# A change to a kernel

A Trainium2 kernel in Tile. Each change is traced through the code before it is run; then its result is given, and at the end why.

## The inputs

From the reference program:

~~~python
D_MODEL = 1024
BATCH = 1
SEQ = 512
DEPTH = 2
GRID_W = 64
N_MIXERS = 4
GROUP_WIDTH = D_MODEL // N_MIXERS
HEAD_DIM = 64
Q_BLOCK = 128
EPS = 1e-6
NA_HEADS = GROUP_WIDTH // HEAD_DIM
NA_WIN_ROWS = 8
NA_WIN_COLS = 16
DIFF_HEADS = GROUP_WIDTH // HEAD_DIM
DIFF_QK_DIM = HEAD_DIM // 2
DIFF_V_DIM = HEAD_DIM
GQA_HEADS = GROUP_WIDTH // HEAD_DIM
GQA_KV_HEADS = GQA_HEADS // 2
ROPE_THETA = 10000.0
MLA_HEADS = GROUP_WIDTH // HEAD_DIM
MLA_Q_LORA = GROUP_WIDTH
MLA_KV_LORA = GROUP_WIDTH // 2
MLA_NOPE_DIM = HEAD_DIM
MLA_ROPE_DIM = HEAD_DIM // 2
MLA_V_DIM = HEAD_DIM
D_FF = -(-8 * D_MODEL // (3 * 256)) * 256
IN_SIZES = (
    NA_HEADS * HEAD_DIM, NA_HEADS * HEAD_DIM, NA_HEADS * HEAD_DIM,
    DIFF_HEADS * 2 * DIFF_QK_DIM, DIFF_HEADS * 2 * DIFF_QK_DIM, DIFF_HEADS * DIFF_V_DIM,
    GQA_HEADS * HEAD_DIM, GQA_KV_HEADS * HEAD_DIM, GQA_KV_HEADS * HEAD_DIM,
    MLA_Q_LORA, MLA_KV_LORA, MLA_ROPE_DIM,
)
IN_WIDTH = sum(IN_SIZES)
def setup_inputs(seed: int = 0) -> dict:
    key = jax.random.key(seed)
    ks = jax.random.split(key, 21)
    def normal(k, shape, scale):
        return scale * jax.random.normal(k, shape, jnp.float32)
    def gain(k, shape):
        return 1.0 + normal(k, shape, 0.05)
    return {
        "x": normal(ks[0], (BATCH, SEQ, D_MODEL), 1.0),
        "pre_mix_norm": gain(ks[1], (DEPTH, D_MODEL)),
        "w_in": normal(ks[2], (DEPTH, D_MODEL, IN_WIDTH), D_MODEL ** -0.5),
        "na_rel_bias": normal(ks[3], (DEPTH, NA_HEADS, 2 * NA_WIN_ROWS - 1, 2 * NA_WIN_COLS - 1), 0.1),
        "diff_lambda_q1": normal(ks[4], (DEPTH, DIFF_QK_DIM), 0.1),
        "diff_lambda_k1": normal(ks[5], (DEPTH, DIFF_QK_DIM), 0.1),
        "diff_lambda_q2": normal(ks[6], (DEPTH, DIFF_QK_DIM), 0.1),
        "diff_lambda_k2": normal(ks[7], (DEPTH, DIFF_QK_DIM), 0.1),
        "diff_subln": gain(ks[8], (DEPTH, DIFF_V_DIM)),
        "gqa_q_norm": gain(ks[9], (DEPTH, HEAD_DIM)),
        "gqa_k_norm": gain(ks[10], (DEPTH, HEAD_DIM)),
        "mla_q_norm": gain(ks[11], (DEPTH, MLA_Q_LORA)),
        "mla_kv_norm": gain(ks[12], (DEPTH, MLA_KV_LORA)),
        "mla_w_uq": normal(ks[13], (DEPTH, MLA_Q_LORA, MLA_HEADS * (MLA_NOPE_DIM + MLA_ROPE_DIM)), MLA_Q_LORA ** -0.5),
        "mla_w_ukv": normal(ks[14], (DEPTH, MLA_KV_LORA, MLA_HEADS * (MLA_NOPE_DIM + MLA_V_DIM)), MLA_KV_LORA ** -0.5),
        "w_o": normal(ks[15], (DEPTH, MIX_WIDTH, D_MODEL), MIX_WIDTH ** -0.5),
        "post_mix_norm": gain(ks[16], (DEPTH, D_MODEL)),
        "pre_ffn_norm": gain(ks[17], (DEPTH, D_MODEL)),
        "ffn_w_gate_up": normal(ks[18], (DEPTH, D_MODEL, 2 * D_FF), D_MODEL ** -0.5),
        "ffn_w_down": normal(ks[19], (DEPTH, D_FF, D_MODEL), D_FF ** -0.5),
        "post_ffn_norm": gain(ks[20], (DEPTH, D_MODEL)),
    }
def setup_inputs(seed=0):
    import zlib
    import numpy as np
    out = dict(_drawn_inputs(seed))
    spreads = {}
    factors = {'na_rel_bias': 3.024,
     'diff_lambda_q2': 15.057,
     'gqa_q_norm': 8.0,
     'gqa_k_norm': 8.0,
     'mla_q_norm': 7.344,
     'mla_kv_norm': 4.343,
     'diff_lambda_q1': 2.822}
    for name, (base, spread) in spreads.items():
        noise = np.random.default_rng([zlib.crc32(name.encode()), seed]).standard_normal(out[name].shape)
        drawn = base * np.exp(spread * noise) if base else spread * noise
        out[name] = __import__('jax').numpy.asarray(drawn.astype(out[name].dtype))
    for name, factor in factors.items():
        out[name] = (out[name] * factor).astype(out[name].dtype)
    return out
~~~

## The kernel

This version passes the check below. Parts that the changes do not touch are left out, as marked.

~~~python
import math
from contextlib import ExitStack
import concourse.bass as bass
import concourse.tile as tile
from concourse import mybir
from concourse.masks import make_identity
from concourse._compat import with_exitstack
F32 = mybir.dt.float32
F32R = mybir.dt.float32r
AF = mybir.ActivationFunctionType
ALU = mybir.AluOpType
AX = mybir.AxisListType
P = 128
S = 512
D = 1024
DEPTH = 2
EPS = 1e-6
NT = S // P
ND = D // P
NF = 2816 // P
CH = 1024
ATTN_SCALE = 64 ** -0.5
DIFF_SCALE = 32 ** -0.5
MLA_SCALE = 96 ** -0.5
NA_K0 = (0, 64, 192, 256)
@with_exitstack
def encoder_kernel(
    ctx: ExitStack,
    tc: tile.TileContext,
    x, win_f, win_v, win_g, win_m, wuq, wukv, wo, wgu, wdn, nrm, natab, alibi,
    gqw, mlw, subw, lamv, cosg, sing, cosk, sink, cosq, sinq, out,
):
    nc = tc.nc
    V, A, G, PE, SP = nc.vector, nc.scalar, nc.gpsimd, nc.tensor, nc.sync
    const = ctx.enter_context(tc.tile_pool(name="const", bufs=1))
    wp = ctx.enter_context(tc.tile_pool(name="wp", bufs=1))
    gp = ctx.enter_context(tc.tile_pool(name="gp", bufs=1))
    sm = ctx.enter_context(tc.tile_pool(name="sm", bufs=1))
    ps = ctx.enter_context(tc.tile_pool(name="ps", bufs=1, space=bass.MemoryType.PSUM))
    PSB = {"mm": 3, "sc": 2, "tp": 2, "av": 1}
    def bank(tag):
        return ps.tile([P, 512], F32, name=f"ps_{tag}", tag=tag, bufs=PSB[tag])
    def small(n, tag, bufs=8):
        return sm.tile([P, n], F32, name=tag, tag=tag, bufs=bufs)
    ident = const.tile([P, P], F32, name="ident")
    make_identity(nc, ident)
    mhalf = const.tile([P, 8], F32, name="mhalf")
    V.memset(mhalf, -0.5)
    bones = const.tile([P, 2], F32, name="bones")
# ... lines 50 to 52 left out
    cosg_t = const.tile([P, NT, 64], F32, name="cosg_t")
    sing_t = const.tile([P, NT, 64], F32, name="sing_t")
    cosk_t = const.tile([P, NT, 32], F32, name="cosk_t")
    sink_t = const.tile([P, NT, 32], F32, name="sink_t")
    xs = gp.tile([P, NT, D], F32, name="xs")
    def load_norm(l, j, w):
        SP.dma_start(w, nrm[l, j])
        return w
    wcnt = [0]
    def load_w(src, n, lo_eng="v"):
        raw = wp.tile([P, CH], F32, name="raw", tag="raw", bufs=2)
        hi = wp.tile([P, CH], F32R, name="whi", tag="whi", bufs=4)
        lo = wp.tile([P, CH], F32R, name="wlo", tag="wlo", bufs=4)
        SP.dma_start(raw[:, :n], src)
        A.activation(hi[:, :n], raw[:, :n], AF.Copy)
        e = G if lo_eng == "g" else V
        e.tensor_tensor(lo[:, :n], raw[:, :n], hi[:, :n].bitcast(F32), ALU.subtract)
        return hi, lo
    def rstd_from(ss, n, inv):
        r = small(n, "rs")
        V.tensor_scalar(r, ss, inv, EPS, ALU.mult, ALU.add)
        o = small(n, "rstd")
        G.tensor_tensor(o, r, mhalf[:, :n], ALU.pow)
        return o
    def rstd_sum(ss):
        st = small(1, "sst")
        V.tensor_tensor(st, ss[:, 0:1], ss[:, 1:2], ALU.add)
        return rstd_from(st, 1, 1.0 / D)
    def split(dst_hi, dst_lo, src, scale=None):
        if scale is None:
            A.activation(dst_hi, src, AF.Copy)
            V.tensor_tensor(dst_lo, src, dst_hi.bitcast(F32), ALU.subtract)
        else:
            A.activation(dst_hi, src, AF.Copy if isinstance(scale, float) else AF.Identity, scale=scale)
            V.scalar_tensor_tensor(dst_lo, src, scale, dst_hi.bitcast(F32), ALU.mult, ALU.subtract)
    def mm3(o, lh, ll, rh, rl, start, stop):
        PE.matmul(o, lh, rh, start=start, stop=False)
        PE.matmul(o, ll, rh, start=False, stop=False)
        PE.matmul(o, lh, rl, start=False, stop=stop)
    def prenorm_tile(t, w, hT_h, hT_l, half):
        ss = small(2, "ss")
        for h in range(2):
            A.activation(half("jk"), xs[:, t, h * 512:(h + 1) * 512], AF.Square, accum_out=ss[:, h:h + 1])
        r = rstd_sum(ss)
        for g in range(2):
            sl = slice(g * 512, (g + 1) * 512)
            xn = half("xn")
            V.scalar_tensor_tensor(xn, xs[:, t, sl], r, w[:, sl], ALU.mult, ALU.mult)
            tp = bank("tp")
            for j in range(4):
                PE.transpose(tp[:, j * P:(j + 1) * P], xn[:, j * P:(j + 1) * P], ident)
            tv = tp.rearrange("p (j q) -> p j q", j=4)
            split(hT_h[:, 4 * g:4 * g + 4, t * P:(t + 1) * P],
                  hT_l[:, 4 * g:4 * g + 4, t * P:(t + 1) * P], tv)
    def postnorm_tile(t, halves, w, half):
        ss = small(2, "ss")
        for h in range(2):
            A.activation(half("jk"), halves[h], AF.Square, accum_out=ss[:, h:h + 1])
        r = rstd_sum(ss)
        for h in range(2):
            sl = slice(h * 512, (h + 1) * 512)
            u = half("u")
            V.scalar_tensor_tensor(u, halves[h], r, w[:, sl], ALU.mult, ALU.mult)
            V.tensor_tensor(xs[:, t, sl], xs[:, t, sl], u, ALU.add)
    def new_hT():
        h = gp.tile([P, ND, S], F32R, name="hT_h", tag="hT_h")
        lo = gp.tile([P, ND, S], F32R, name="hT_l", tag="hT_l")
        return h, lo
    def mixers(l, hT_h, hT_l, ap):
        done = set()
        def stk():
            return ap.tile([P, S], F32R, name="stk", tag="stk", bufs=18)
        def tmp():
            return ap.tile([P, S], F32, name="tmp", tag="tmp", bufs=2)
        def new_mix():
            return ap.tile([P, S], F32, name="mix", tag="mix", bufs=ND)
        def new_p():
            return ap.tile([P, S], F32, name="p", tag="p", bufs=6)
        def new_v(n):
            return ap.tile([P, NT, n, P], F32R, name="v", tag=f"v{n}", bufs=n // 2)
        def new_tab():
            return ap.tile([P, CH], F32, name="tab", tag="tab", bufs=2)
        def proj_feat(src):
            hi, lo = load_w(src, 1024, "g")
            o = bank("mm")
            for d in range(ND):
                sl = slice(d * P, (d + 1) * P)
                mm3(o, hi[:, sl], lo[:, sl], hT_h[:, d, :], hT_l[:, d, :], d == 0, d == ND - 1)
                if d % 2 == 1:
                    yield 1.3
            return o
        def load_tok(src, n, e="g"):
            return [load_w(src[c], 2 * n, e) for c in range(4)]
        def proj_tok(ws, n, t):
            o = bank("mm")
            for d in range(ND):
                hi, lo = ws[d // 2]
                sl = slice((d % 2) * n, (d % 2) * n + n)
                tt = slice(t * P, (t + 1) * P)
                mm3(o[:, :n], hT_h[:, d, tt], hT_l[:, d, tt], hi[:, sl], lo[:, sl], d == 0, d == ND - 1)
                if d % 2 == 1:
                    yield 1.3
            return o
        def hl(src, scale=None):
            h, lo = stk(), stk()
            split(h, lo, src, scale)
            return h, lo
        def cp(dst, src):
            SP.dma_start(dst.bitcast(F32), src.bitcast(F32))
        def put_v(vt, t, src):
            s_ = src.rearrange("p (h c) -> p h c", c=64)
            split(vt[:, t, :, 0:64], vt[:, t, :, 64:128], s_)
        def pair_q(o, scale):
            h, lo = hl(o, scale)
            qa, qb = stk(), stk()
            cp(qa[0:64, :], h[0:64, :])
            cp(qa[64:128, :], lo[0:64, :])
            cp(qb[0:64, :], h[64:128, :])
            cp(qb[64:128, :], lo[64:128, :])
            return qa, qb
        def pair_k(o):
            h, lo = hl(o)
            res = []
            for b in range(2):
                kh, kl = stk(), stk()
                for c in range(2):
                    cp(kh[c * 64:c * 64 + 64, :], h[b * 64:b * 64 + 64, :])
                    cp(kl[c * 64:c * 64 + 64, :], lo[b * 64:b * 64 + 64, :])
                res.append((kh, kl))
            return res
# ... lines 183 to 192 left out
        nlam = small(1, "nlam", 1)
        V.tensor_tensor(nlam, le[:, 1:2], le[:, 0:1], ALU.subtract)
        V.tensor_scalar(nlam, nlam, -lambda_init, None, ALU.add)
        sw = small(1, "sw", 1)
        SP.dma_start(sw, subw[l])
        V.tensor_scalar(sw, sw, 1.0 - lambda_init, None, ALU.mult)
        gw = ap.tile([P, P], F32, name="gw", tag="gw", bufs=1)
        SP.dma_start(gw, gqw[l])
        mw = small(3, "mw", 1)
        SP.dma_start(mw, mlw[l])
        vts = {}
        Q = {}
        K = {}
        def proj_stream():
            def diff_stacks(pr):
                def build(o, scale, lay, dma):
                    if dma:
                        hls = hl(o, scale)
                        res = [stk() for _ in range(4)]
                        for j in range(4):
                            for c in range(4):
                                cp(res[j][32 * c:32 * c + 32, :], hls[lay[c]][32 * j:32 * j + 32, :])
                        return res
                    res = [stk() for _ in range(4)]
                    blk = [[r_[32 * c:32 * c + 32, :] for c in range(4)] for r_ in res]
                    h1, l1 = lay.index(0), lay.index(1)
                    h2, l2 = 3 - lay[::-1].index(0), 3 - lay[::-1].index(1)
                    for j in range(4):
                        A.activation(blk[j][h1], o[32 * j:32 * j + 32, :], AF.Copy, scale=scale)
                        V.scalar_tensor_tensor(blk[j][l1], o[32 * j:32 * j + 32, :], scale, blk[j][h1].bitcast(F32),
                                               ALU.mult, ALU.subtract)
                    for j in range(4):
                        G.tensor_scalar(blk[j][h2], blk[j][h1].bitcast(F32), 1.0, 1.0, ALU.mult, ALU.mult)
                        if j % 2:
                            V.tensor_copy(blk[j][l2], blk[j][l1].bitcast(F32))
                        else:
                            A.activation(blk[j][l2], blk[j][l1].bitcast(F32), AF.Copy)
                    return res
                o = yield from proj_feat(win_f[l, 2 * pr])
                qs = build(o, DIFF_SCALE, (0, 0, 1, 1), pr > 0)
                o = yield from proj_feat(win_f[l, 2 * pr + 1])
                ks = build(o, 1.0, (0, 1, 0, 1), pr > 0)
                for hh in range(2):
                    Q["df", 2 * pr + hh] = qs[2 * hh:2 * hh + 2]
                    K["df", 2 * pr + hh] = ks[2 * hh:2 * hh + 2]
                done.add(f"df{pr}")
            ws = load_tok(win_v[l], 512, "v")
            vts["na"], vts["df"] = new_v(4), new_v(4)
            for t in range(NT):
                o = yield from proj_tok(ws, 512, t)
                put_v(vts["na"], t, o[:, 0:256])
                put_v(vts["df"], t, o[:, 256:512])
            done.add("v")
            yield from diff_stacks(0)
            yield from diff_stacks(1)
            if l == 0:
                SP.dma_start(cosk_t, cosk)
                SP.dma_start(sink_t, sink)
                SP.dma_start(cosg_t, cosg)
                SP.dma_start(sing_t, sing)
            ws = load_tok(win_m[l], 416)
            kr = tmp().rearrange("p (t c) -> p t c", t=NT)
            G.memset(kr[:, :, 0:64], 0.0)
            cn = [new_mix().rearrange("p (t c) -> p t c", t=NT) for _ in range(3)]
            for t in range(NT):
                o = yield from proj_tok(ws, 416, t)
                jk = tmp()
                ss = small(2, "mss")
                A.activation(jk[:, 0:256], o[:, 0:256], AF.Square, accum_out=ss[:, 0:1])
                A.activation(jk[:, 256:384], o[:, 256:384], AF.Square, accum_out=ss[:, 1:2])
                V.tensor_scalar(ss[:, 0:1], ss[:, 0:1], 0.5, None, ALU.mult)
                r = rstd_from(ss, 2, 1.0 / 128)
                for j in range(3):
                    V.tensor_scalar(cn[j][:, t, :], o[:, j * P:(j + 1) * P], r[:, j // 2:j // 2 + 1], None, ALU.mult)
                ks_ = small(32, "kst", 2)
                V.tensor_tensor(kr[:, t, 64:96], o[:, 384:416], cosk_t[:, t, :], ALU.mult)
                V.tensor_tensor(ks_[:, 0:16], o[:, 400:416], sink_t[:, t, 0:16], ALU.mult)
                V.tensor_tensor(ks_[:, 16:32], o[:, 384:400], sink_t[:, t, 16:32], ALU.mult)
                V.tensor_tensor(kr[:, t, 64:96], kr[:, t, 64:96], ks_, ALU.add)
            for pr in range(2):
                o = yield from proj_feat(win_f[l, 4 + 2 * pr])
                qs = pair_q(o, ATTN_SCALE)
                o = yield from proj_feat(win_f[l, 5 + 2 * pr])
                ks = pair_k(o)
                for hh in range(2):
                    Q["na", 2 * pr + hh] = qs[hh]
                    K["na", 2 * pr + hh] = ks[hh]
                done.add(f"na{pr}")
            cT = []
            for j in range(3):
                tp = bank("tp")
                for t in range(NT):
                    PE.transpose(tp[:, t * P:(t + 1) * P], cn[j][:, t, :], ident)
                h, lo = stk(), stk()
                split(h, lo, tp, mw[:, j:j + 1])
                cT.append((h, lo))
                yield 0.5
            tp = bank("tp")
            for t in range(NT):
                PE.transpose(tp[0:96, t * P:(t + 1) * P], kr[:, t, 0:96], ident)
            krs = new_mix().bitcast(F32R)
            split(krs[64:96, :], krs[96:128, :], tp[64:96, :])
            uh, ul = load_w(wuq[l], 1024, "g")
            kh_, kl_ = load_w(wukv[l], 512, "g")
            yield 0.5
            def proj_q(m):
                o = bank("mm")
                for j in range(2):
                    sl = slice((j * 4 + m) * P, (j * 4 + m + 1) * P)
                    mm3(o, uh[:, sl], ul[:, sl], cT[j][0], cT[j][1], j == 0, j == 1)
                return o
            co, si = tmp(), tmp()
            SP.dma_start(co, cosq)
            SP.dma_start(si, sinq)
            o1 = proj_q(2)
            o2 = proj_q(3)
            V.scalar_tensor_tensor(co, o1, MLA_SCALE, co, ALU.mult, ALU.mult)
            V.scalar_tensor_tensor(si, o2, MLA_SCALE, si, ALU.mult, ALU.mult)
            V.tensor_tensor(co, co, si, ALU.add)
            yield 2.6
            qr = (new_mix().bitcast(F32R), new_mix().bitcast(F32R))
            split(qr[0], qr[1], co)
            vts["ml"] = new_v(4)
            for t in range(NT):
                o = bank("mm")
                tt = slice(t * P, (t + 1) * P)
                mm3(o[:, :256], cT[2][0][:, tt], cT[2][1][:, tt], kh_[:, 256:512], kl_[:, 256:512], True, True)
                put_v(vts["ml"], t, o[:, 0:256])
                yield 0.35
            st = [[None] * 4 for _ in range(4)]
            def ml_q(pr):
                o = proj_q(pr)
                for h in (2 * pr, 2 * pr + 1):
                    st[h][0], st[h][1] = stk(), stk()
                    hf = 64 * (h % 2)
                    split(st[h][0][0:64, :], st[h][1][0:64, :], o[hf:hf + 64, :], MLA_SCALE)
                    for i in range(2):
                        cp(st[h][i][64:96, :], qr[i][32 * h:32 * h + 32, :])
                    Q["ml", h] = st[h][0:2]
            def ml_k(pr):
                o = bank("mm")
                sl = slice(pr * P, (pr + 1) * P)
                mm3(o, kh_[:, sl], kl_[:, sl], cT[2][0], cT[2][1], True, True)
                for h in (2 * pr, 2 * pr + 1):
                    st[h][2], st[h][3] = stk(), stk()
                    hf = 64 * (h % 2)
                    split(st[h][2][0:64, :], st[h][3][0:64, :], o[hf:hf + 64, :])
                    for i in range(2):
                        cp(st[h][2 + i][64:96, :], krs[64 + 32 * i:96 + 32 * i, :])
                    K["ml", h] = st[h][2:4]
                done.add(f"ml{pr}")
            for pr in range(2):
                ml_q(pr)
                yield 1.3
                ml_k(pr)
                yield 0.65
            while ("na", 3) not in done:
                yield None
            ws = load_tok(win_g[l], 512)
            vts["gq"] = new_v(2)
            qa_, qb_ = new_tab(), new_tab()
            qk = [v_.rearrange("p (t c) -> p t c", t=NT) for v_ in (qa_[:, 0:S], qa_[:, S:2 * S], qb_[:, 0:S])]
            for t in range(NT):
                o = yield from proj_tok(ws, 512, t)
                jk = tmp()
                A.activation(jk[:, 0:384], o[:, 0:384], AF.Square)
                ss = small(6, "gss")
                V.tensor_reduce(ss, jk[:, 0:384].rearrange("p (a b) -> p a b", a=6), AX.X, ALU.add)
                r = rstd_from(ss, 6, 1.0 / 64)
                nf = tmp()[:, 0:384]
                n = nf.rearrange("p (a b) -> p a b", a=6)
                V.tensor_tensor(n, o[:, 0:384].rearrange("p (a b) -> p a b", a=6),
                                r.rearrange("p (a b) -> p a b", b=1).broadcast_to([P, 6, 64]), ALU.mult)
                put_v(vts["gq"], t, o[:, 384:512])
                for a, b, c in ((0, 4, 0), (4, 6, 64)):
# ... lines 368 to 382 left out
            def tposed(j):
                tp = bank("tp")
                for t in range(NT):
                    PE.transpose(tp[:, t * P:(t + 1) * P], qk[j][:, t, :], ident)
                return tp
# ... lines 388 to 396 left out
        stream = proj_stream()
        def pump(us):
            while us > 0:
                c = next(stream, None)
                if c is None:
                    return
                us -= c
        def need(key):
            while key not in done:
                next(stream)
        def softmax_raw(o, bias, dst):
# ... lines 408 to 411 left out
            else:
                n = bias.shape[-1]
                src, sgn = ap.tile([P, S], F32, name="s", tag="s", bufs=2)[:, :n], -1.0
# ... lines 415 to 421 left out
        def soft_step(hd, qt):
            kind, i = hd["key"]
            q, k = Q[hd["key"]], K[hd["key"]]
            tt = slice(qt * P, (qt + 1) * P)
            p1 = new_p()
            hd["p"].append(p1)
            if kind == "df":
                p2 = ap.tile([P, S], F32, name="p2", tag="p2", bufs=1)
                rs = []
                for s_, p in ((0, p1), (1, p2)):
                    o = bank("sc")
                    PE.matmul(o, q[s_][:, tt], k[s_], start=True, stop=True)
                    rs.append(softmax_raw(o, hd["tab"][:, 384 - P * qt:896 - P * qt], p))
                G.tensor_scalar(p2, p2, rs[1], nlam, ALU.mult, ALU.mult)
                V.scalar_tensor_tensor(p1, p1, rs[0], p2, ALU.mult, ALU.add)
                return
            o = bank("sc")
            b = None
            k0, n = (NA_K0[qt], 256) if kind == "na" else (0, S)
            o, pd = o[:, :n], p1[:, k0:k0 + n]
            if kind == "ml":
                mm3(o, q[0][0:96, tt], q[1][0:96, tt], k[0][0:96, :], k[1][0:96, :], True, True)
            else:
                PE.matmul(o, q[:, tt], k[0][:, k0:k0 + n], start=True, stop=False)
                PE.matmul(o, q[:, tt], k[1][:, k0:k0 + n], start=False, stop=True)
            if kind == "na":
                b = hd["tab"][:, qt * 256:qt * 256 + 256]
                lo, hi = (qt // 2) * P, (qt // 2) * P + 384
                for a0, a1 in ((lo, k0), (k0 + n, hi)):
                    if a1 > a0:
                        G.memset(p1[:, a0:a1], 0.0)
            r = softmax_raw(o, b, pd)
            G.tensor_scalar(pd, pd, r, 1.0, ALU.mult, ALU.mult)
        def key_tiles(u):
            hd, qp, kp = u
            if hd["key"][0] == "na":
                return [qp, qp + 1] if kp == 0 else [qp + 2]
            return [2 * kp, 2 * kp + 1]
        def tp_step(u):
            hd, qp, kp = u
            tp = bank("tp")
            kts = key_tiles(u)
            for k, kt in enumerate(kts):
                for q in range(2):
                    c = (2 * k + q) * P
                    PE.transpose(tp[:, c:c + P], hd["p"][2 * qp + q][:, kt * P:(kt + 1) * P], ident)
            ph = ap.tile([P, S], F32R, name="pTh", tag="pTh", bufs=2)
            pl = ap.tile([P, S], F32R, name="pTl", tag="pTl", bufs=2)
            n = len(kts) * 256
            split(ph[:, :n], pl[:, :n], tp[:, :n])
            hd["pT"][qp, kp] = (ph, pl)
        def av_step(u):
            hd, qp, kp = u
            if qp == 0 and kp == 0:
                hd["av"] = bank("av")
            kind, i = hd["key"]
            vt = vts[kind]
            j = i // 2 if kind == "gq" else i
            o = hd["av"][:, qp * 256:qp * 256 + 256]
            kts = key_tiles(u)
            for k, kt in enumerate(kts):
                for w, pt in enumerate(hd["pT"][qp, kp]):
                    PE.matmul(o, vt[:, kt, j, :], pt[:, k * 256:k * 256 + 256],
                              start=(kp == 0 and k == 0 and w == 0), stop=(kp == 1 and k == len(kts) - 1 and w == 1))
            if qp == 1 and kp == 1:
                fin_step(hd)
        def fin_step(hd):
            up = ap.tile([64, S], F32, name="avu", tag="avu", bufs=1)
            A.activation(up, hd["av"][64:128, :], AF.Copy)
            hf = hd["half"] * 64
            V.tensor_tensor(mix[hd["e"]][hf:hf + 64, :], hd["av"][0:64, :], up, ALU.add)
            if hd["key"][0] == "df" and hd["half"] == 1:
                later.append([1, subln(mix[hd["e"]])])
        def subln(m):
            sq = tmp()
            A.activation(sq, m, AF.Square)
            yield
            o = bank("tp")
            for qt in range(NT):
                PE.matmul(o[:, 2 * qt:2 * qt + 2], sq[:, qt * P:(qt + 1) * P], bones, start=True, stop=True)
            r = rstd_from(o[:, 0:8], 8, 1.0 / 64)
            rv = tmp()
            V.tensor_copy(rv.rearrange("p (a d) -> p a d", a=8),
                          r.rearrange("p (a b) -> p a b", b=1).broadcast_to([P, 8, 64]))
            yield
            yield
            o2 = bank("tp")
            for qt in range(NT):
                PE.transpose(o2[:, qt * P:(qt + 1) * P], rv[:, qt * P:(qt + 1) * P], ident)
            V.scalar_tensor_tensor(m, m, sw, o2, ALU.mult, ALU.mult)
        later = []
        units = []
        rates = {"df": 2.0, "na": 1.6, "ml": 1.3, "gq": 0}
        for kind, e0 in (("df", 2), ("na", 0), ("ml", 6), ("gq", 4)):
            for i in range(4):
                hd = dict(key=(kind, i), e=e0 + i // 2, half=i % 2, p=[], pT={})
                units += [(hd, u // 2, u % 2) for u in range(4)]
        mix = [None] * ND
        LAG = 4
        for n in range(len(units) + LAG + 1):
            if n < len(units):
                hd, a, b = units[n]
                kind, i = hd["key"]
                if a == 0 and b == 0:
                    done.add(hd["key"])
                    need(f"{kind}{i // 2}")
                    if hd["half"] == 0:
                        mix[hd["e"]] = new_mix()
                    if kind in ("df", "na"):
                        hd["tab"] = new_tab()
                        if kind == "df":
                            SP.dma_start(hd["tab"][:, :896], alibi[i])
                        else:
                            SP.dma_start(hd["tab"], natab[l, i])
                soft_step(hd, 2 * a + b)
            for g in list(later):
                if next(g[1], 0) == 0:
                    later.remove(g)
            if LAG <= n < len(units) + LAG:
                tp_step(units[n - LAG])
            if n > LAG:
                av_step(units[n - LAG - 1])
            if n < len(units):
                pump(rates[kind])
        for g in later:
            for _ in g[1]:
                pass
        def half(kind):
            tag, n = {"jk": ("s", 2), "u": ("tmp", 2), "xn": ("pTh", 2)}[kind]
            return ap.tile([P, S], F32, name=kind, tag=tag, bufs=n)
        return mix, stk, half, new_p, new_tab
    E_ORDER = [2, 3, 0, 1, 6, 7, 4, 5]
    def out_proj(l, mix, stk, half, new_p, new_tab):
        w1 = load_norm(l, 1, new_tab())
        w2 = load_norm(l, 2, new_tab())
        mh, ml = {}, {}
        for e in E_ORDER:
            mh[e], ml[e] = stk(), stk()
            A.activation(mh[e], mix[e], AF.Copy)
            G.tensor_tensor(ml[e], mix[e], mh[e].bitcast(F32), ALU.subtract)
        hT = new_hT()
        y0 = [new_p() for _ in range(NT)]
        for h in range(2):
            ws = [load_w(wo[l, h, c], 1024) for c in range(4)]
            for t in range(NT):
                o = bank("mm")
                tt = slice(t * P, (t + 1) * P)
                for i, e in enumerate(E_ORDER):
                    hi, lo = ws[i // 2]
                    sl = slice((i % 2) * 512, (i % 2) * 512 + 512)
                    mm3(o, mh[e][:, tt], ml[e][:, tt], hi[:, sl], lo[:, sl], i == 0, i == ND - 1)
                if h == 0:
                    A.activation(y0[t], o, AF.Copy)
                else:
                    postnorm_tile(t, [y0[t], o], w1, half)
                    prenorm_tile(t, w2, hT[0], hT[1], half)
        return hT
    def ffn(l, fp, hT):
        hT_h, hT_l = hT
        ah = fp.tile([P, NF, S], F32R, name="ah", tag="ah", bufs=1)
        al = fp.tile([P, NF, S], F32R, name="al", tag="al", bufs=1)
        def half(kind):
            tag, n = {"jk": ("jk", 1), "u": ("sg", 3), "xn": ("xn", 2)}[kind]
            return fp.tile([P, S], F32, name=kind, tag=tag, bufs=n)
        def gu_mm(o, wt, c0, c1):
            hi, lo = wt
            for d in range(ND):
                sl = slice(d * P, (d + 1) * P)
                mm3(o[:, c0:c1], hi[:, sl], lo[:, sl], hT_h[:, d, c0:c1], hT_l[:, d, c0:c1], d == 0, d == ND - 1)
        first = []
        for f in range(2):
            for j, tag in ((0, "mm"), (1, "sc")):
                wt = load_w(wgu[l, f, j], 1024)
                o = bank(tag)
                gu_mm(o, wt, 0, 256)
                first.append((o, wt))
        for o, wt in first:
            gu_mm(o, wt, 256, 512)
        for f in range(NF):
            if f < 2:
                o2 = [first[2 * f][0], first[2 * f + 1][0]]
            else:
                o2 = []
                for j, tag in ((0, "mm"), (1, "sc")):
                    wt = load_w(wgu[l, f, j], 1024)
                    o = bank(tag)
                    gu_mm(o, wt, 0, S)
                    o2.append(o)
            sg = half("u")
            A.activation(sg, o2[0], AF.Silu)
            V.tensor_tensor(sg, sg, o2[1], ALU.mult)
            A.activation(ah[:, f, :], sg, AF.Copy)
            G.tensor_tensor(al[:, f, :], sg, ah[:, f, :].bitcast(F32), ALU.subtract)
        w1 = load_norm(l, 3, fp.tile([P, D], F32, name="nw", tag="nw", bufs=2))
        last = l == DEPTH - 1
        hT = None
        if not last:
            w2 = load_norm(l + 1, 0, fp.tile([P, D], F32, name="nw", tag="nw", bufs=2))
            hT = new_hT()
        acc = [[bank("tp"), bank("tp")], [bank("av"), bank("mm")], [bank("sc"), bank("sc")], [bank("mm"), bank("mm")]]
        LAST = 4
        def dn(f, t, wt, hs=(0, 1)):
            hi, lo = wt
            tt = slice(t * P, (t + 1) * P)
            for h in hs:
                sl = slice(h * 512, (h + 1) * 512)
                mm3(acc[t][h], ah[:, f, tt], al[:, f, tt], hi[:, sl], lo[:, sl], f == 0, f == NF - 1)
        for f in range(NF - LAST):
            wt = load_w(wdn[l, f], 1024)
            for t in range(NT):
                dn(f, t, wt)
        wts = [load_w(wdn[l, f], 1024) for f in range(NF - LAST, NF)]
        for t in range(NT):
            for h in range(2):
                for i in range(LAST):
                    dn(NF - LAST + i, t, wts[i], (h,))
            postnorm_tile(t, acc[t], w1, half)
            if last:
                SP.dma_start(out[t * P:(t + 1) * P, :], xs[:, t, :])
            else:
                prenorm_tile(t, w2, hT[0], hT[1], half)
        return hT
    with tc.tile_pool(name="pn", bufs=1) as pn:
        SP.dma_start(xs[:, 0, :], x[:, 0, :])
        w = load_norm(0, 0, pn.tile([P, D], F32, name="nw", tag="nw", bufs=1))
        for t in range(1, NT):
            SP.dma_start(xs[:, t, :], x[:, t, :])
        hT = new_hT()
        for t in range(NT):
            prenorm_tile(t, w, hT[0], hT[1], lambda k: pn.tile([P, S], F32, name="pnt", tag="pnt" + k, bufs=2 if k == "jk" else 4))
    for l in range(DEPTH):
        with tc.tile_pool(name=f"ap{l}", bufs=1) as ap:
            hT = out_proj(l, *mixers(l, hT[0], hT[1], ap))
        with tc.tile_pool(name=f"fp{l}", bufs=1) as fp:
            hT = ffn(l, fp, hT)
_INS = ["x", "win_f", "win_v", "win_g", "win_m", "wuq", "wukv", "wo", "wgu", "wdn", "nrm", "natab", "alibi",
        "gqw", "mlw", "subw", "lamv", "cosg", "sing", "cosk", "sink", "cosq", "sinq"]
_OUTS = [((512, 1024), "float32")]
def _rope_tables(pos, d):
    import numpy as np
    inv = (np.float32(10000.0) ** (-np.arange(0, d, 2, dtype=np.float32) / np.float32(d))).astype(np.float32)
    ang = pos.astype(np.float32)[:, None] * inv[None, :]
    c, s = np.cos(ang), np.sin(ang)
    return np.concatenate([c, c], 1), np.concatenate([-s, s], 1)
def _layout(inp):
# ... lines 667 to 669 left out
    xc = a["x"].reshape(8, 64, D).transpose(1, 0, 2).reshape(S, D)
    r["x"] = xc.reshape(NT, P, D).transpose(1, 0, 2)
    wi = a["w_in"].reshape(DEPTH, ND, P, 2464)
    def feat(c0):
        return wi[:, :, :, c0:c0 + P].transpose(0, 2, 1, 3).reshape(DEPTH, P, ND * P)
    def tok(cols):
        w = wi[:, :, :, cols]
        n = w.shape[-1]
        return w.reshape(DEPTH, 4, 2, P, n).transpose(0, 1, 3, 2, 4).reshape(DEPTH, 4, P, 2 * n)
# ... lines 679 to 688 left out
    order = [2, 3, 0, 1, 6, 7, 4, 5]
# ... lines 690 to 708 left out
    pr = np.arange(P)[:, None]
# ... lines 710 to 715 left out
    r["subw"] = np.tile(a["diff_subln"], (1, 2))[:, :, None]
# ... lines 717 to 720 left out
    cc, sc = _rope_tables(pos % 64, 32)
# ... lines 722 to 726 left out
    r["cosq"], r["sinq"] = np.tile(cp_.T, (4, 1)), np.tile(sp_.T, (4, 1))
    return r
def kernel(**inputs):
# ... lines 730 to 737 left out
    for name in _INS:
        a = _np.ascontiguousarray(laid[name], dtype=_np.float32)
        arrays[f"in_{name}_dram"] = a
        args.append(nc.dram_tensor(f"in_{name}_dram", a.shape, _mybir.dt.from_np(a.dtype), kind="ExternalInput").ap())
    for i, (shape, dtype) in enumerate(_OUTS):
        dt = _mybir.dt.from_np(_np.dtype(dtype))
        args.append(nc.dram_tensor(f"out_{i}_dram", shape, dt, kind="ExternalOutput").ap())
# ... lines 745 to 749 left out
~~~

## The check

Each version is built for the chip and then run in the instruction-level simulator with its race detector on. The run must end, and the outputs must be finite and agree with the reference within bounds. A version can fail by a data race, a semaphore race, a deadlock, NaN or inf, wrong values, a read of memory that it has not written, or a refusal by the build. The simulator fills memory that was never written with NaN and refuses most reads of bytes that still belong to an earlier tile. Tile gives a tile its slot at its first write; tiles of one tag take their slots in the order in which the code first writes them, while other ready work may be reordered; a deadlock over slots is found when the kernel is built.

## Change 1, to the kernel above

~~~diff
--- before.py
+++ after.py
@@ -23,6 +23,21 @@
 DIFF_SCALE = 32 ** -0.5
 MLA_SCALE = 96 ** -0.5
 NA_K0 = (0, 64, 192, 256)
+class PinnedTensor:
+    def __init__(self, tc):
+        self.tc, self.prev = tc, None
+    def _pin(self, ins):
+        if self.prev is not None:
+            self.tc.add_manual_dep(
+                ins.ins, self.prev,
+                mybir.DependencyInfo(mybir.DependencyClass.NoSync, mybir.DependencyReason.DATA),
+                reason="tensor engine order",
+            )
+        self.prev = ins.ins.name
+    def matmul(self, *a, **k):
+        self._pin(self.tc.nc.tensor.matmul(*a, **k))
+    def transpose(self, *a, **k):
+        self._pin(self.tc.nc.tensor.transpose(*a, **k))
 @with_exitstack
 def encoder_kernel(
     ctx: ExitStack,
@@ -31,7 +46,8 @@
     gqw, mlw, subw, lamv, cosg, sing, cosk, sink, cosq, sinq, out,
 ):
     nc = tc.nc
-    V, A, G, PE, SP = nc.vector, nc.scalar, nc.gpsimd, nc.tensor, nc.sync
+    V, A, G, SP = nc.vector, nc.scalar, nc.gpsimd, nc.sync
+    PE = PinnedTensor(tc)
     const = ctx.enter_context(tc.tile_pool(name="const", bufs=1))
     wp = ctx.enter_context(tc.tile_pool(name="wp", bufs=1))
     gp = ctx.enter_context(tc.tile_pool(name="gp", bufs=1))
@@ -94,16 +110,20 @@
         for h in range(2):
             A.activation(half("jk"), xs[:, t, h * 512:(h + 1) * 512], AF.Square, accum_out=ss[:, h:h + 1])
         r = rstd_sum(ss)
+        xns = []
         for g in range(2):
             sl = slice(g * 512, (g + 1) * 512)
-            xn = half("xn")
-            V.scalar_tensor_tensor(xn, xs[:, t, sl], r, w[:, sl], ALU.mult, ALU.mult)
-            tp = bank("tp")
-            for j in range(4):
-                PE.transpose(tp[:, j * P:(j + 1) * P], xn[:, j * P:(j + 1) * P], ident)
-            tv = tp.rearrange("p (j q) -> p j q", j=4)
-            split(hT_h[:, 4 * g:4 * g + 4, t * P:(t + 1) * P],
-                  hT_l[:, 4 * g:4 * g + 4, t * P:(t + 1) * P], tv)
+            xns.append(half("xn"))
+            V.scalar_tensor_tensor(xns[g], xs[:, t, sl], r, w[:, sl], ALU.mult, ALU.mult)
+        def turn():
+            for g in range(2):
+                tp = bank("tp")
+                for j in range(4):
+                    PE.transpose(tp[:, j * P:(j + 1) * P], xns[g][:, j * P:(j + 1) * P], ident)
+                tv = tp.rearrange("p (j q) -> p j q", j=4)
+                split(hT_h[:, 4 * g:4 * g + 4, t * P:(t + 1) * P],
+                      hT_l[:, 4 * g:4 * g + 4, t * P:(t + 1) * P], tv)
+        return turn
     def postnorm_tile(t, halves, w, half):
         ss = small(2, "ss")
         for h in range(2):
@@ -118,7 +138,7 @@
         h = gp.tile([P, ND, S], F32R, name="hT_h", tag="hT_h")
         lo = gp.tile([P, ND, S], F32R, name="hT_l", tag="hT_l")
         return h, lo
-    def mixers(l, hT_h, hT_l, ap):
+    def mixers(l, hT_h, hT_l, turns, ap):
         done = set()
         def stk():
             return ap.tile([P, S], F32R, name="stk", tag="stk", bufs=18)
@@ -240,11 +260,23 @@
             vts["na"], vts["df"] = new_v(4), new_v(4)
             for t in range(NT):
                 o = yield from proj_tok(ws, 512, t)
+                if turns:
+                    turns.pop(0)()
                 put_v(vts["na"], t, o[:, 0:256])
                 put_v(vts["df"], t, o[:, 256:512])
             done.add("v")
             yield from diff_stacks(0)
             yield from diff_stacks(1)
+            def na_stacks(pr):
+                o = yield from proj_feat(win_f[l, 4 + 2 * pr])
+                qs = pair_q(o, ATTN_SCALE)
+                o = yield from proj_feat(win_f[l, 5 + 2 * pr])
+                ks = pair_k(o)
+                for hh in range(2):
+                    Q["na", 2 * pr + hh] = qs[hh]
+                    K["na", 2 * pr + hh] = ks[hh]
+                done.add(f"na{pr}")
+            yield from na_stacks(0)
             if l == 0:
                 SP.dma_start(cosk_t, cosk)
                 SP.dma_start(sink_t, sink)
@@ -269,15 +301,7 @@
                 V.tensor_tensor(ks_[:, 0:16], o[:, 400:416], sink_t[:, t, 0:16], ALU.mult)
                 V.tensor_tensor(ks_[:, 16:32], o[:, 384:400], sink_t[:, t, 16:32], ALU.mult)
                 V.tensor_tensor(kr[:, t, 64:96], kr[:, t, 64:96], ks_, ALU.add)
-            for pr in range(2):
-                o = yield from proj_feat(win_f[l, 4 + 2 * pr])
-                qs = pair_q(o, ATTN_SCALE)
-                o = yield from proj_feat(win_f[l, 5 + 2 * pr])
-                ks = pair_k(o)
-                for hh in range(2):
-                    Q["na", 2 * pr + hh] = qs[hh]
-                    K["na", 2 * pr + hh] = ks[hh]
-                done.add(f"na{pr}")
+            yield from na_stacks(1)
             cT = []
             for j in range(3):
                 tp = bank("tp")
@@ -490,9 +514,13 @@
             A.activation(up, hd["av"][64:128, :], AF.Copy)
             hf = hd["half"] * 64
             V.tensor_tensor(mix[hd["e"]][hf:hf + 64, :], hd["av"][0:64, :], up, ALU.add)
-            if hd["key"][0] == "df" and hd["half"] == 1:
-                later.append([1, subln(mix[hd["e"]])])
-        def subln(m):
+            if hd["half"] == 1:
+                if hd["key"][0] == "df":
+                    later.append(subln(hd["e"]))
+                else:
+                    final.add(hd["e"])
+        def subln(e):
+            m = mix[e]
             sq = tmp()
             A.activation(sq, m, AF.Square)
             yield
@@ -509,9 +537,62 @@
             for qt in range(NT):
                 PE.transpose(o2[:, qt * P:(qt + 1) * P], rv[:, qt * P:(qt + 1) * P], ident)
             V.scalar_tensor_tensor(m, m, sw, o2, ALU.mult, ALU.mult)
+            final.add(e)
+        def half(kind):
+            tag, n = {"jk": ("s", 2), "u": ("tmp", 2), "xn": ("p", 6)}[kind]
+            return ap.tile([P, S], F32, name=kind, tag=tag, bufs=n)
+        def out_stream():
+            w1 = load_norm(l, 1, new_tab())
+            w2 = load_norm(l, 2, new_tab())
+            mh, ml = {}, {}
+            def mm_e(o, ws, t, i):
+                e = E_ORDER[i]
+                tt = slice(t * P, (t + 1) * P)
+                hi, lo = ws[i // 2]
+                sl = slice((i % 2) * 512, (i % 2) * 512 + 512)
+                mm3(o, mh[e][:, tt], ml[e][:, tt], hi[:, sl], lo[:, sl], i == 0, i == ND - 1)
+            ws = [load_w(wo[l, 0, c], 1024) for c in range(4)]
+            banks = [bank("mm") for _ in range(3)]
+            for i, e in enumerate(E_ORDER):
+                while e not in final:
+                    yield None
+                mh[e], ml[e] = stk(), stk()
+                A.activation(mh[e], mix[e], AF.Copy)
+                G.tensor_tensor(ml[e], mix[e], mh[e].bitcast(F32), ALU.subtract)
+                if i == ND - 1:
+                    break
+                for t in range(3):
+                    mm_e(banks[t], ws, t, i)
+                    yield 0.64
+                if i == ND - 2:
+                    while "soft" not in done:
+                        yield None
+                    banks.append(bank("sc"))
+                    for k in range(ND - 1):
+                        mm_e(banks[3], ws, 3, k)
+                        yield 0.64
+            y0 = []
+            for t in range(NT):
+                mm_e(banks[t], ws, t, ND - 1)
+                y0.append(new_p())
+                A.activation(y0[t], banks[t], AF.Copy)
+            ws = [load_w(wo[l, 1, c], 1024) for c in range(4)]
+            hT = new_hT()
+            turns = []
+            for t in range(NT):
+                o = bank("mm")
+                for i in range(ND):
+                    mm_e(o, ws, t, i)
+                if t >= 2:
+                    turns.pop(0)()
+                postnorm_tile(t, [y0[t], o], w1, half)
+                turns.append(prenorm_tile(t, w2, hT[0], hT[1], half))
+            res.append((hT, turns))
+        res = []
+        final = set()
         later = []
         units = []
-        rates = {"df": 2.0, "na": 1.6, "ml": 1.3, "gq": 0}
+        rates = {"df": 2.4, "na": 1.4, "ml": 1.4, "gq": 0.84}
         for kind, e0 in (("df", 2), ("na", 0), ("ml", 6), ("gq", 4)):
             for i in range(4):
                 hd = dict(key=(kind, i), e=e0 + i // 2, half=i % 2, p=[], pT={})
@@ -525,6 +606,10 @@
                 if a == 0 and b == 0:
                     done.add(hd["key"])
                     need(f"{kind}{i // 2}")
+                    if (kind, i) == ("gq", 0):
+                        while next(stream, None) is not None:
+                            pass
+                        stream = out_stream()
                     if hd["half"] == 0:
                         mix[hd["e"]] = new_mix()
                     if kind in ("df", "na"):
@@ -533,50 +618,27 @@
                             SP.dma_start(hd["tab"][:, :896], alibi[i])
                         else:
                             SP.dma_start(hd["tab"], natab[l, i])
+                    if n == 0:
+                        pump(5.0)
                 soft_step(hd, 2 * a + b)
+                rate = rates[kind]
+                pump(rate / 2)
+            else:
+                done.add("soft")
+                rate = 2.0
             for g in list(later):
-                if next(g[1], 0) == 0:
+                if next(g, 0) == 0:
                     later.remove(g)
             if LAG <= n < len(units) + LAG:
                 tp_step(units[n - LAG])
+            pump(rate / 2)
             if n > LAG:
                 av_step(units[n - LAG - 1])
-            if n < len(units):
-                pump(rates[kind])
-        for g in later:
-            for _ in g[1]:
-                pass
-        def half(kind):
-            tag, n = {"jk": ("s", 2), "u": ("tmp", 2), "xn": ("pTh", 2)}[kind]
-            return ap.tile([P, S], F32, name=kind, tag=tag, bufs=n)
-        return mix, stk, half, new_p, new_tab
+        for _ in stream:
+            pass
+        return res[0]
     E_ORDER = [2, 3, 0, 1, 6, 7, 4, 5]
-    def out_proj(l, mix, stk, half, new_p, new_tab):
-        w1 = load_norm(l, 1, new_tab())
-        w2 = load_norm(l, 2, new_tab())
-        mh, ml = {}, {}
-        for e in E_ORDER:
-            mh[e], ml[e] = stk(), stk()
-            A.activation(mh[e], mix[e], AF.Copy)
-            G.tensor_tensor(ml[e], mix[e], mh[e].bitcast(F32), ALU.subtract)
-        hT = new_hT()
-        y0 = [new_p() for _ in range(NT)]
-        for h in range(2):
-            ws = [load_w(wo[l, h, c], 1024) for c in range(4)]
-            for t in range(NT):
-                o = bank("mm")
-                tt = slice(t * P, (t + 1) * P)
-                for i, e in enumerate(E_ORDER):
-                    hi, lo = ws[i // 2]
-                    sl = slice((i % 2) * 512, (i % 2) * 512 + 512)
-                    mm3(o, mh[e][:, tt], ml[e][:, tt], hi[:, sl], lo[:, sl], i == 0, i == ND - 1)
-                if h == 0:
-                    A.activation(y0[t], o, AF.Copy)
-                else:
-                    postnorm_tile(t, [y0[t], o], w1, half)
-                    prenorm_tile(t, w2, hT[0], hT[1], half)
-        return hT
-    def ffn(l, fp, hT):
+    def ffn(l, fp, hT, turns):
         hT_h, hT_l = hT
         ah = fp.tile([P, NF, S], F32R, name="ah", tag="ah", bufs=1)
         al = fp.tile([P, NF, S], F32R, name="al", tag="al", bufs=1)
@@ -595,6 +657,7 @@
                 o = bank(tag)
                 gu_mm(o, wt, 0, 256)
                 first.append((o, wt))
+            turns.pop(0)()
         for o, wt in first:
             gu_mm(o, wt, 256, 512)
         for f in range(NF):
@@ -635,25 +698,32 @@
             for h in range(2):
                 for i in range(LAST):
                     dn(NF - LAST + i, t, wts[i], (h,))
+            if turns and t >= 2:
+                turns.pop(0)()
             postnorm_tile(t, acc[t], w1, half)
             if last:
                 SP.dma_start(out[t * P:(t + 1) * P, :], xs[:, t, :])
             else:
-                prenorm_tile(t, w2, hT[0], hT[1], half)
-        return hT
+                turns.append(prenorm_tile(t, w2, hT[0], hT[1], half))
+        return hT, turns
     with tc.tile_pool(name="pn", bufs=1) as pn:
         SP.dma_start(xs[:, 0, :], x[:, 0, :])
         w = load_norm(0, 0, pn.tile([P, D], F32, name="nw", tag="nw", bufs=1))
         for t in range(1, NT):
             SP.dma_start(xs[:, t, :], x[:, t, :])
         hT = new_hT()
+        turns = []
         for t in range(NT):
-            prenorm_tile(t, w, hT[0], hT[1], lambda k: pn.tile([P, S], F32, name="pnt", tag="pnt" + k, bufs=2 if k == "jk" else 4))
+            tn = prenorm_tile(t, w, hT[0], hT[1], lambda k: pn.tile([P, S], F32, name="pnt", tag="pnt" + k, bufs=2 if k == "jk" else 8))
+            if t < 2:
+                tn()
+            else:
+                turns.append(tn)
     for l in range(DEPTH):
         with tc.tile_pool(name=f"ap{l}", bufs=1) as ap:
-            hT = out_proj(l, *mixers(l, hT[0], hT[1], ap))
+            hT, turns = mixers(l, hT[0], hT[1], turns, ap)
         with tc.tile_pool(name=f"fp{l}", bufs=1) as fp:
-            hT = ffn(l, fp, hT)
+            hT, turns = ffn(l, fp, hT, turns)
 _INS = ["x", "win_f", "win_v", "win_g", "win_m", "wuq", "wukv", "wo", "wgu", "wdn", "nrm", "natab", "alibi",
         "gqw", "mlw", "subw", "lamv", "cosg", "sing", "cosk", "sink", "cosq", "sinq"]
 _OUTS = [((512, 1024), "float32")]
~~~

### Trace

1. The hunks, in order.
 - `PinnedTensor` adds a manual edge from each TensorE instruction to the one traced before it, and `PE` becomes that object.
 - `prenorm_tile` writes two `xn` tiles and returns `turn()`, which holds the "tp" banks, transposes and splits.
 - `mixers` takes `turns` and pops one after each "v" `proj_tok`.
 - `na_stacks(0)` moves ahead of the `win_m` projection ("stk", bufs 18), and `na_stacks(1)` stays behind it.
 - `fin_step` and `subln` fill `final`; `half("xn")` moves from "pTh" to "p".
 - `out_stream` replaces `out_proj` (three "mm" banks, one "sc", then "stk", "p", "tab").
 - Rates become 2.4, 1.4, 1.4, 0.84, with half pumped before `tp_step` and half after it; `pump(5.0)` runs at n = 0.
 - `ffn` pops two turns at its start and defers its own; "pn" keeps 8 `xn` buffers.

2. Pin direction. `add_manual_dep(ins.ins, self.prev, ...)` makes the new instruction depend on the previous one. Every `PE.matmul` and `PE.transpose` goes through it, so the scheduler may no longer place a ready TensorE instruction ahead of a blocked one. Each slot wait met by a TensorE instruction must therefore be released without any TensorE work traced after it. This governs the steps below.

3. Names. `stream = out_stream()` is assigned in `mixers`' own body, so `pump` and `need` see it. `res` and `final` are bound before the generator first runs. `E_ORDER` is bound before `mixers` is called. At ("gq", 0), ("na", 3) is already in `done`, so the drain loop does not stop on a `yield None` from that wait. These close.

4. Deferred turns and closed pools. The `xn` tiles of t = 2 and 3 lie in "pn" but are read inside `mixers`. A release depends on all of a tile's accessors, which are traced before scheduling begins. The turns follow `proj_tok` t = 0 and t = 1, which use `wp`, `gp` and PSUM. `put_v` of t = 0 may wait for the old pool's space, while `proj_tok` of t = 1 has another "mm" bank. In `ffn` both pops precede the first `fp` write, `sg`. The order has no cycle here; whether the builder accepts a tile after its pool closes is not shown.

5. Stream position. `need("df0")` ends at the first yield of `diff_stacks(1)`, called yield 1. `pump(5.0)` takes four more at 1.3, reaching 5. At df, each half pump is 1.2, hence one yield, so two per unit. After unit 15 the stream is at 5 + 32 = 37. The yields are df1 1-8, na0 9-16, `win_m` 17-32, na1 33-40, cT 41-43 (0.5 each), `kr` 44 (0.5), `co`/`si` 45 (2.6), ml V 46-49 (0.35 each).

6. "stk" at na0. Yield 17 falls in unit 5's second pump. Live are 4 of df head 1, 8 of df1 and 2 of na q, so 14. `pair_k` adds 6, giving 20 against 18. Can this block TensorE? The last two K tiles wait for the head 1 scores of units 6 and 7. No TensorE instruction before those reads the new K tiles, and `win_m` takes no stk. It closes as a delay.

7. "tmp" (bufs 2) against `subln`. `kr` holds one. The first `subln` starts at n = 13 and its `sq` is freed by matmuls at n = 14. `jk` of t = 3 is traced at yield 33, in unit 13's second pump, after `sq`. Only one "mm" bank waits on it, and others are free. `co` and `si` are traced at n = 18, before the second `subln` at n = 21. This closes too.

8. Units 16 to 19 at rate 1.4, half pump 0.7. Unit 16 takes yields 38 and 39. Unit 17 takes 40, then 41 and 42 (0.5 + 0.5). Unit 18 takes 43 and 44, then 45. Unit 19's first pump takes 46 and 47 (0.7 - 0.35 - 0.35 = 0), its second 48 and 49. So all four ml V projections, t = 0..3, are traced within n = 19.

9. Where do their results go? `vts["ml"] = new_v(4)` uses tag "v4" with `bufs=n // 2`, that is 2. `vts["na"]` and `vts["df"]` own both slots. The na tile is still needed by every na head. The df tile is read by `av_step(units[n - LAG - 1])`: n = 19 gives unit 14 and n = 20 gives unit 15, the last df unit. Its slot is freed only after the n = 20 matmuls, so the first `put_v(vts["ml"], 0, ...)` has no slot before them.

10. Which banks do the projections need? `o = bank("mm")` has 3 banks. `proj_q(2)` and `proj_q(3)` free theirs through the two `scalar_tensor_tensor`s, which need only `co` and `si`. V projections t = 0, 1 and 2 then fill all three. Each bank is freed only by its `put_v`. The t = 3 matmul (yield 49, second pump of n = 19) needs the bank of an earlier t.

11. The cycle. Matmul t = 3 waits for a "mm" bank; that bank waits for `put_v` into `vts["ml"]`; that write waits for the df slot of "v4"; that slot waits for the `av_step` matmuls of units 14 and 15. Both are traced after the t = 3 matmul, since `pump(rate / 2)` precedes `av_step` at n = 19, and unit 15 comes at n = 20. The pin holds them behind t = 3. Without the pin they could be placed first; with it nothing on the cycle can move.

12. Sensitivity of the count. A stream one unit later would put t = 2 and 3 in the second pump of n = 20, still ahead of `av_step(units[15])`. A slip of half a pump therefore changes nothing. The left-out lines 183 to 192 precede `proj_stream`, so they add no yield to the count.

13. Remaining places, briefly. `out_stream` holds three "mm" banks while waiting for `final`, but `proj_stream` is drained by then and no one else takes "mm". The fourth accumulator takes "sc" only after `soft` is in `done`. All of this comes after the ml V cycle in layer 0.

14. Weighing. The cycle in step 11 holds on every schedule that respects the pin, and slot cycles are found while building. The closed-pool reads of step 4 are only a possibility. The forecast is a deadlock over the "mm" banks and the "v4" slots.

Verdict before the run: it deadlocks (chance of passing: 7 in 100).

### Result

The version deadlocked.

~~~text
DeadlockException: Deadlock detected!
Tile sw_6174 (needed by I-6175, InstDMACopy from kernel.py::217) is waiting for a slot of tag 'sw' (without tag= or offset=, a tile's tag is its name) of pool 'sm' (bufs=1); all of that tag's slots are held by sw_201.
Tile whi_2047 (needed by I-2050, InstActivation from kernel.py::83) is waiting for a slot of tag 'whi' (without tag= or offset=, a tile's tag is its name) of pool 'wp' (bufs=4); all of that tag's slots are held by whi_1619, whi_1625, whi_2035, whi_2041.
Tile raw_2825 (needed by I-2828, InstDMACopy from kernel.py::82) is waiting for a slot of tag 'raw' (without tag= or offset=, a tile's tag is its name) of pool 'wp' (bufs=2); all of that tag's slots are held by raw_2046, raw_2052.
Tile v_1681 (needed by I-1686, InstActivation from kernel.py::99) is waiting for a slot of tag 'v4' of pool 'ap0' (bufs=2); all of that tag's slots are held by v_232, v_233.
Tile ps_mm_1709 (needed by I-1710, InstMatmult from kernel.py::38) is waiting for a slot of tag 'mm' of pool 'ps' (bufs=3); all of that tag's slots are held by ps_mm_1682, ps_mm_1688, ps_mm_1703.
Tile p_1848 (needed by I-1852, InstMemset from kernel.py::476) is waiting for a slot of tag 'p' (without tag= or offset=, a tile's tag is its name) of pool 'ap0' (bufs=6); all of that tag's slots are held by p_1472, p_1519, p_1587, p_1664, p_1721, p_1804.
Tile tab_2019 (needed by I-2020, InstDMACopy from kernel.py::620) is waiting for a slot of tag 'tab' (without tag= or offset=, a tile's tag is its name) of pool 'ap0' (bufs=2); all of that tag's slots are held by tab_1719, tab_1909.
If the tiles on a line above must be live at the same time, raise bufs= for their tag or give some of them another tag.
  line 815, in kernel: with _tile.TileContext(nc) as tc:
~~~

## Trying a fix

Step 11 found it: v_1681 is `vts["ml"]`, barred by v_232 and v_233; ps_mm_1709 is the t = 3 bank behind ps_mm_1682, ps_mm_1688 and ps_mm_1703. The ml V projections must be traced after head df 3's last `av_step`; waiting there needs no extra space.

~~~diff
--- before.py
+++ after.py
@@ -337,4 +337,6 @@
             qr = (new_mix().bitcast(F32R), new_mix().bitcast(F32R))
             split(qr[0], qr[1], co)
+            while ("fin", "df", 3) not in done:
+                yield None
             vts["ml"] = new_v(4)
             for t in range(NT):
@@ -511,4 +513,5 @@
                 fin_step(hd)
         def fin_step(hd):
+            done.add(("fin",) + hd["key"])
             up = ap.tile([64, S], F32, name="avu", tag="avu", bufs=1)
             A.activation(up, hd["av"][64:128, :], AF.Copy)
~~~

The V projections now start at n = 21, after the n = 20 matmuls that free the df slot, so each `put_v` can release its bank. The `ml_q` and `ml_k` calls fall at n = 22 and 23: three "mm" banks cover them, and "stk" refills after unit 23 and the last cT reads. The main risk is the left-out gq code with "stk" and "tp", now traced during the ml units, then `out_stream` with its 16 held stk tiles. Chance of passing: 77 in 100.

The patched version passed the check.

The run confirms that the wait before `vts["ml"] = new_v(4)` breaks the cycle; the patched version was not run on a chip. The patch cures the fault and moves V projections t = 0 to 2 from n = 19 to n = 21. "The ml V projections must be traced after" is too wide: with three banks, only t = 3 had to wait. "stk" also refills later than forecast: the last `ml_k(1)` tiles wait for units 27 and 31.

## Why change 1 failed

The pin makes every TensorE instruction wait for the one traced before it, so an evacuation may depend only on matmuls traced earlier than the projection that next needs its bank. The rule comes from the code (`add_manual_dep`, `bufs=n // 2`) and the message. Before the change, the old rates and order put the V projections at n = 21, after unit 15's AV step, and no manual edge fixed the TensorE order.

On a chip. The build stops while the instructions are being ordered, so no program exists and nothing reaches a chip.

The trace in hindsight. Step 11 decided it, resting on the pump count in steps 5 and 8 and the two-slot tag in step 9. The message's ids fit step 8: `ps_mm_1682` and `ps_mm_1688` are 6 apart, `ps_mm_1688` and `ps_mm_1703` 15 apart. The extra 9 match one `tp_step` (three tiles, four transposes, two split instructions) between t = 1 and t = 2. Step 4 left open whether a tile may be used after its pool closes; the patched version keeps that code and passes, so the build accepts it. Step 6's "stk" wait does not appear in the message.

To carry over. When a change fixes TensorE to trace order, check for each projection that every matmul needed to release the slot its evacuation writes is traced before the projections run out of PSUM banks.
